# A change to a kernel

A Trainium2 kernel in Tile. Each change is traced through the code before it is run; then its result is given, and at the end why.

## The inputs

From the reference program:

~~~python
D_MODEL = 1024
BATCH = 1
SEQ = 2048
DEPTH = 1
EPS = 1e-6
HG_HEADS = 8
HG_DK = 128
HG_DV = 128
HG_KW = HG_HEADS * HG_DK
HG_WIDTH = HG_HEADS * HG_DV
HG_CHUNK = 64
M2_HEADDIM = 64
M2_WIDTH = D_MODEL
M2_HEADS = M2_WIDTH // M2_HEADDIM
M2_GROUPS = 2
M2_STATE = 128
M2_CONV = 4
M2_CHUNK = 128
M2_CONV_DIM = M2_WIDTH + 2 * M2_GROUPS * M2_STATE
MIX_WIDTH = HG_WIDTH + M2_WIDTH
IN_COLS = 2 * HG_KW + 2 * HG_WIDTH + M2_WIDTH + M2_CONV_DIM + M2_HEADS
kernel_name = "hymba_style_hgrn2_mamba2_hybrid"
_first_inputs = setup_inputs
_narrow_inputs = setup_inputs
~~~

The reference program's inputs, by name, type and shape:

~~~text
x: float32 [1, 2048, 1024]
norm_w: float32 [1, 1024]
w_in: float32 [1, 1024, 6672]
hg_lb_logits: float32 [2, 1024]
hg_norm_w: float32 [1, 1024]
m2_conv_w: float32 [1, 4, 1536]
m2_conv_b: float32 [1, 1536]
m2_dt_bias: float32 [1, 16]
m2_a_log: float32 [1, 16]
m2_d_skip: float32 [1, 16]
m2_norm_w: float32 [1, 1024]
w_out: float32 [1, 2048, 1024]
final_norm_w: float32 [1024]
~~~

## The kernel

This version passes the check below. Parts that the changes do not touch are left out, as marked.

~~~python
from contextlib import ExitStack
import concourse.bass as bass
import concourse.tile as tile
from concourse import mybir
from concourse._compat import with_exitstack
F32 = mybir.dt.float32
F32R = mybir.dt.float32r
I32 = mybir.dt.int32
AF = mybir.ActivationFunctionType
ALU = mybir.AluOpType
AX = mybir.AxisListType
PSUM = bass.MemoryType.PSUM
DRAM = bass.MemoryType.DRAM
P = 128
D = 1024
KT = D // P
S = 2048
TB = 512
NTB = S // TB
WIN = 128
NW = TB // WIN
HG = 8
M2H = 16
# ... lines 24 to 31 stand in the diff
    nc = tc.nc
    V, A, G, T = nc.vector, nc.scalar, nc.gpsimd, nc.tensor
    cp = ctx.enter_context(tc.tile_pool(name="cp", bufs=1))
    wp = ctx.enter_context(tc.tile_pool(name="wp", bufs=2))
    dp = ctx.enter_context(tc.tile_pool(name="dp", bufs=1, space=DRAM))
    pj = ctx.enter_context(tc.tile_pool(name="pj", bufs=2, space=PSUM))
    px = ctx.enter_context(tc.tile_pool(name="px", bufs=6, space=PSUM))
    def bank(name):
        return px.tile([P, TB], F32, tag="mx", name=name)
# ... lines 41 to 60 left out
    rsk = rows[32:48].rearrange("(c h) -> h c", h=2)
    mhalf = cp.tile([P, 1], F32, name="mhalf")
    G.memset(mhalf, -0.5)
# ... lines 64 to 82 stand in the diff
            state["next"] += 1
        return wtiles[i]
    def rstd_cols(r, ss, n):
        G.tensor_scalar(r, ss, 1.0 / n, EPS, ALU.mult, ALU.add)
        G.tensor_tensor(r, r, mhalf.broadcast_to([P, r.shape[-1]]), op=ALU.pow)
    def ss_cols(acc, ps, k=0, n=1):
        nw = acc.shape[-1] // P
        for w in range(nw):
            T.matmul(ps[:, 2 * w:2 * w + 2], lhsT=acc[:, w * P:(w + 1) * P], rhs=ones[:, 0:2],
                     start=(k == 0 and w == 0), stop=(k == n - 1 and w == nw - 1))
        return ps[:, 0:2 * nw].rearrange("p (w r) -> p w r", r=2)[:, :, 0]
    def sum_rows(acc, ps, k=0, n=1):
        T.matmul(ps, lhsT=ones, rhs=acc, start=(k == 0), stop=(k == n - 1))
    def rstd_rows(r, ps, n):
        A.activation(r, ps, AF.Sqrt, scale=1.0 / n, bias=epst)
# ... lines 98 to 104 stand in the diff
    md32 = cp.tile([P, 32], F32, name="md32")
    V.tensor_add(md32, ident[:, 0:32], ident[:, 32:64])
    for i in (2, 3):
# ... lines 108 to 110 left out
    for b in (2, 8):
        nb = 32 // b
        bm = cp.tile([P, nb], F32, name=f"bm{b}")
        V.tensor_reduce(bm, md32.rearrange("p (k r) -> p k r", r=b), axis=AX.X, op=ALU.add)
        bm4 = bm.rearrange("p (g j) -> p g j", j=4)
        m = cp.tile([P, nb // 4, 6, b], F32, name=f"mask{b}")
        for slot, blk in enumerate((0, 1, 2, 1, 0, 0)):
            V.tensor_copy(m[:, :, slot, :], bm4[:, :, blk].unsqueeze(2).broadcast_to([P, nb // 4, b]))
# ... lines 119 to 124 left out
    def lower_bounds():
        V.tensor_tensor(lmx, lbl[:, :, 0], lbl[:, :, 1], op=ALU.max)
        for r in range(2):
            V.tensor_tensor(le[:, :, r], lbl[:, :, r], lmx, op=ALU.subtract)
        A.activation(le, le, AF.Exp)
        V.tensor_tensor(lmx, le[:, :, 0], le[:, :, 1], op=ALU.add)
        V.reciprocal(lmx, lmx)
        V.tensor_tensor(lb, le[:, :, 0], lmx, op=ALU.mult)
        V.tensor_scalar(oml, lb, -1.0, 1.0, ALU.mult, ALU.add)
        A.activation(warm, le[:, 0, 0:1], AF.Sigmoid)
    atts = []
    for i in range(2):
        att = cp.tile([P, NW, P], F32, name=f"att{i}")
        V.memset(att, 0.0)
        atts.append(att)
    hgS = cp.tile([P, HG, P], F32, name="hgS")
    m2S = cp.tile([P, 8, P], F32, name="m2S")
    V.memset(hgS, 0.0)
    hist = cp.tile([P, 12, 3], F32, name="hist")
    V.memset(hist, 0.0)
    rstg = cp.tile([P, NTB, 2, NW], F32, name="rstg")
    V.memset(rstg, 1.0)
    rsx = cp.tile([P, NTB, NW], F32, name="rsx")
    wd = cp.tile([P, KT, 32], F32R, name="wd")
    wdr = cp.tile([P, KT, 16], F32, name="wdr")
    sel = cp.tile([32, 16], F32, name="sel")
    def m2_consts():
        G.memset(m2S, 0.0)
        nc.gpsimd.dma_start(rw, rows.partition_broadcast(P))
        for i in range(2):
            nc.gpsimd.dma_start(dsk[64 * i:64 * i + 64, :], rsk[i].partition_broadcast(64))
# ... lines 156 to 159 left out
    mix_d = [[dp.tile([P, TB], F32, name=f"mixd{e}_{t}") for t in range(NTB)] for e in range(16)]
    rg_d = [dp.tile([32, P], F32, name=f"rgd{t}") for t in range(2)]
    cs_d = [dp.tile([NW * M2H, P], F32, name=f"csd{t}") for t in range(NTB)]
    mid = ExitStack()
# ... lines 164 to 173 stand in the diff
        m = 1
        for z in shape:
            m *= z
        t = t[:, 0:m]
        if len(shape) == 1:
            return t
        names = "abcd"[:len(shape)]
# ... lines 181 to 193 stand in the diff
        V.tensor_copy(r, ssv)
        rstd_cols(r, r, D)
    raw_rs = {}
# ... lines 197 to 206 stand in the diff
                A.activation(sq, xs[k], AF.Square)
            V.scalar_tensor_tensor(hl[:, k, :], xs[k], nw[:, k:k + 1], hh[:, k, :].bitcast(F32),
                                   op0=ALU.mult, op1=ALU.subtract)
            if k:
                V.tensor_add(acc, acc, sq)
# ... lines 212 to 219 stand in the diff
        if tb not in raw_rs:
# ... lines 221 to 265 stand in the diff
            for k in range(2):
                kk = 2 * c + k
                V.scalar_tensor_tensor(xk[k], xk[k], nw[:, kk:kk + 1], rs, op0=ALU.mult, op1=ALU.mult)
# ... lines 269 to 275 stand in the diff
        if ps is None:
            ps = pj.tile([P, TB], F32, tag="pj", name=name)
        n = 0
        for a, b in ((wh, hh), (wl, hh), (wh, hl)):
            for k in range(KT):
                state["mm"] = T.matmul(ps, lhsT=a[:, k, :], rhs=b[:, k, :], start=(n == 0), stop=(n == 23))
                n += 1
        return ps
    def transpose4(dst_ps, src):
        for w in range(NW):
            T.transpose(dst_ps[:, w * P:(w + 1) * P], src[:, w * P:(w + 1) * P], ident)
    n64 = NW * M2H
    def dt_unit(tb, r):
        def p0():
            hh, hl = hts[tb]
            ps = pj.tile([P, TB], F32, tag="pj", name=f"dt{tb}")
            for n in range(2 * KT):
                T.matmul(ps[0:32, :], lhsT=wd[:, n % KT, :], rhs=(hh, hl)[n // KT][:, n % KT, :],
                         start=(n == 0), stop=(n == 2 * KT - 1))
            r["dT"] = slot("t3", [TB], f"dT{tb}")
            A.copy(r["dT"][0:32, :], ps[0:32, :])
        def st(nm, bufs=1):
            return mp.tile([P, NW, M2H], F32, tag=nm, bufs=bufs, name=f"{nm}{tb}")
        def m0():
            dT = r["dT"]
            pn = bank(f"dtn{tb}")
# ... lines 302 to 304 left out
            bc = lambda a: a.unsqueeze(1).broadcast_to([P, NW, M2H])
            xd, s_, s2, pl = st("xd"), st("ds"), st("ds2"), st("dpl")
            ua = mp.tile([P, NW + 1, M2H], F32, tag="du", bufs=1, name=f"du{tb}")
            u = ua[:, 0:NW, :]
            dt = st("dt", 2)
            V.tensor_tensor(xd, pn[:, :n64].rearrange("p (w h) -> p w h", h=M2H), bc(dtb), op=ALU.add)
# ... lines 311 to 313 left out
            A.activation(ua, ua, AF.Exp)
            V.tensor_scalar(s_, u, 2.0, None, ALU.add)
# ... lines 316 to 318 left out
            V.tensor_scalar(pl, s2, 2.0 / 17, 2.0 / 15, ALU.mult, ALU.add)
            for c in (13, 11, 9, 7, 5, 3, 1):
                V.tensor_tensor(pl, pl, s2, op=ALU.mult)
                V.tensor_scalar(pl, pl, 2.0 / c, None, ALU.add)
            V.tensor_tensor(pl, pl, s_, op=ALU.mult)
            V.scalar_tensor_tensor(dt, xd, 0.0, pl, op0=ALU.max, op1=ALU.add)
            a = st("xd")
            V.scalar_tensor_tensor(a, dt, -1.0, bc(ua[:, NW, :]), op0=ALU.mult, op1=ALU.mult)
            r["dt"], r["a"] = dt, a
        def m1():
            dt = r["dt"]
            pc = bank(f"cs{tb}")
# ... lines 331 to 333 left out
            cs, ecl, dec = st("cs", 2), st("ecl", 2), st("dec", 2)
            pcv = pc[:, 0:2 * n64].rearrange("p (z w h) -> p z w h", z=2, h=M2H)
            V.tensor_copy(cs, pcv[:, 0])
            V.tensor_tensor(dec, pcv[:, 1], cs, op=ALU.subtract)
            A.activation(ecl, pcv[:, 1], AF.Exp)
            A.activation(dec, dec, AF.Exp)
            V.tensor_tensor(dec, dec, dt, op=ALU.mult)
            pt = bank(f"cst{tb}")
            T.transpose(pt[0:n64, 0:P], cs.rearrange("p w h -> p (w h)"), ident)
            cst = mp.tile([n64, P], F32, tag="cst", bufs=1, name=f"cst{tb}")
            A.copy(cst, pt[0:n64, 0:P])
            nc.sync.dma_start(cs_d[tb], cst)
            r.update(cs=cs, ecl=ecl, dec=dec)
        return [p0], [(2, m0), (5, m1)]
    def conv_silu(ps, c, name, dst):
        u = slot("t3", [TB + 3], f"u_{name}")
        A.copy(u[:, 3:], ps)
        G.tensor_copy(u[:, 0:3], hist[:, c, :])
        G.tensor_copy(hist[:, c, :], u[:, TB:TB + 3])
        A.activation(dst, u[:, 3:], AF.Identity, bias=cb_[:, c:c + 1], scale=cw[:, c, 3:4])
        for j in (2, 1, 0):
            V.scalar_tensor_tensor(dst, u[:, j:j + TB], cw[:, c, j:j + 1], dst, op0=ALU.mult, op1=ALU.add)
        A.activation(u[:, 3:], dst, AF.Sigmoid)
        G.tensor_tensor(dst, dst, u[:, 3:], op=ALU.mult)
# ... lines 358 to 373 stand in the diff
        def m1():
            BT, CT = r["BT"], r["CT"]
            Bn, cbT = r["BC"][:, 0], r["BC"][:, 1]
            pc = bank(f"cb{nm}")
            for w in range(NW):
                sl = slice(w * P, (w + 1) * P)
                T.matmul(pc[:, sl], lhsT=BT[:, sl], rhs=CT[:, sl], start=True, stop=True)
            V.tensor_tensor(cbT, pc.rearrange("p (w t) -> p w t", w=NW),
# ... lines 382 to 472 stand in the diff
                G.tensor_tensor(sq["acc"], sq["acc"], t, op=ALU.add)
        def m3():
            ssv = ss_cols(sq["acc"], bank(f"mss{nm}"))
# ... lines 476 to 489 stand in the diff
                n = 0
                for a, b in ((hh, 0), (hh, 1), (hl, 0)):
                    for k in range(KT):
# ... lines 493 to 496 left out
            dst = rec[tb].rearrange("p w h e -> p w (h e)")
            if tb in raw_rs:
                for j in range(2):
                    w = 2 * i + j
                    A.activation(dst[:, w, :], ps[:, 256 * j:256 * j + 256], AF.Copy, scale=rsx[:, tb, w:w + 1])
# ... lines 502 to 513 stand in the diff
            A.activation(f, ps, AF.Sigmoid)
            if ps is not f:
                A.activation(k, ps, AF.Sigmoid, scale=-1.0)
            V.tensor_scalar(f, f, oml[:, hd:hd + 1], lb[:, hd:hd + 1], ALU.mult, ALU.add)
            V.tensor_scalar(k, k, oml[:, hd:hd + 1], None, ALU.mult)
            r["f"], r["k"] = f, k
        def pq():
# ... lines 521 to 533 stand in the diff
            k = r["k"]
            for w in range(NW):
                for j in range(4):
# ... lines 537 to 539 left out
        def m0():
# ... lines 541 to 543 left out
            qr = mvA[:, :, 0:32].rearrange("p w (g r) -> p w g r", r=2)
            qe, qo = qr[:, :, :, 0], qr[:, :, :, 1]
            qfo = mvA[:, :, 32:48]
# ... lines 547 to 553 stand in the diff
                V.tensor_tensor(mb16[:, :, :, 0:4, jj], g4(src), g4(fe), op=ALU.mult)
            r["tot"] = tot = mp.tile([P, 256], F32, tag="tot2", bufs=1, name=f"tot2_{nm}")
            f2 = f.rearrange("p (g r) -> p g r", r=2)
# ... lines 557 to 561 left out
            V.tensor_tensor(atq, pA[:, :, 0:32], md32.unsqueeze(1).broadcast_to([P, NW, 32]), op=ALU.mult)
            V.copy_predicated(atq.rearrange("p w (g r) -> p w g r", r=2)[:, :, :, 1],
                              maskPi.unsqueeze(1).broadcast_to([P, NW, 16]), pA[:, :, 32:48])
        def level(b):
# ... lines 566 to 570 left out
            tb_ = lambda j, n: tt[:, :, j].unsqueeze(2).broadcast_to([P, ng, n])
            V.tensor_tensor(mb[:, :, 4, :], mb[:, :, 3, :], tb_(2, b), op=ALU.mult)
            V.tensor_tensor(mb[:, :, 5:7, :], mb[:, :, 2:5:2, :],
                            tt[:, :, 1].unsqueeze(2).unsqueeze(3).broadcast_to([P, ng, 2, b]), op=ALU.mult)
# ... lines 575 to 581 stand in the diff
                A.copy(nx[:, :, :, 0, :], src[:, :, :, 0, :])
                V.tensor_tensor(nx[:, :, :, 1, :], src[:, :, :, 1, :],
                                t0.unsqueeze(3).broadcast_to([P, 16, 4, 2]), op=ALU.mult)
                V.tensor_tensor(nx[:, :, :, 2:4, :].rearrange("p g s j r -> p g s (j r)"),
# ... lines 586 to 592 stand in the diff
                V.tensor_tensor(nx[:, :, 2:4, :].rearrange("p g j r -> p g (j r)"),
                                mb[:, :, 5:7, :].rearrange("p g j r -> p g (j r)"), tb_(0, 16), op=ALU.mult)
            V.tensor_tensor(tt[:, :, 2], tt[:, :, 2], tt[:, :, 3], op=ALU.mult)
            V.tensor_tensor(tt[:, :, 1], tt[:, :, 1], tt[:, :, 2], op=ALU.mult)
            nt = mp.tile([P, ng], F32, tag=f"tot{4 * b}", bufs=1, name=f"tot{4 * b}_{nm}")
            V.tensor_tensor(nt, tt[:, :, 0], tt[:, :, 1], op=ALU.mult)
            kv = k.rearrange("p (g j r) -> p g j r", j=4, r=b)[:, :, 0:3, :]
            V.tensor_tensor(kv, kv, tt[:, :, 1:4].unsqueeze(3).broadcast_to([P, ng, 3, b]), op=ALU.mult)
# ... lines 601 to 603 left out
            for s0, s1, j0 in ((0, 3, 1), (3, 4, 3), (4, 6, 2)):
                n = s1 - s0
                mkk = masks[b][:, :, s0:s1, :].rearrange("p g s r -> p g (s r)")
                V.copy_predicated(
                    av[:, :, :, j0:j0 + n, :].rearrange("p w g s r -> p w g (s r)"),
                    mkk.unsqueeze(1).broadcast_to([P, NW, gq, n * b]),
                    pv5[:, :, :, s0:s1, :].rearrange("p w g s r -> p w g (s r)"))
        def m1():
# ... lines 612 to 619 stand in the diff
        def m3():
            tot, k, qa, att = r["tot"], r["k"], r["qa"], r["att"]
            ph = bank(f"H{nm}")
            ph2 = ph[:, 0:64].rearrange("p (y c) -> p y c", y=2)
            for w in range(NW):
                for i in range(2):
                    o, p0 = w * P + 64 * i, 64 * (w % 2) + 32 * i
                    T.matmul(ph2[p0:p0 + 32, w // 2, :], lhsT=k[:, o:o + 32], rhs=qa[:, o + 32:o + 64],
                             start=True, stop=True)
            t32 = tot.rearrange("p (g j) -> p g j", j=2)
            q32 = qa.rearrange("p (g j r) -> p g j r", j=2, r=32)
            k32 = k.rearrange("p (g j r) -> p g j r", j=2, r=32)
            b32 = lambda j: t32[:, :, j].unsqueeze(2).broadcast_to([P, 8, 32])
# ... lines 633 to 636 left out
            for a in range(2):
                for i in range(2):
                    A.copy(att[64 * i:64 * i + 32, a::2, 64 * i + 32:64 * i + 64],
                           ph2[64 * a + 32 * i:64 * a + 32 * i + 32, :, :])
        def m4():
            k, qa, att, t64 = r["k"], r["qa"], r["att"], r["t64"]
            ph = bank(f"G{nm}")
            ph2 = ph[:, 0:128].rearrange("p (y c) -> p y c", y=2)
            for w in range(NW):
                o, p0 = w * P, 64 * (w % 2)
                T.matmul(ph2[p0:p0 + 64, w // 2, :], lhsT=k[:, o:o + 64], rhs=qa[:, o + 64:o + 128],
                         start=True, stop=True)
            t64v = t64.rearrange("p (g j) -> p g j", j=2)
            q64 = qa.rearrange("p (g j r) -> p g j r", j=2, r=64)
            k64 = k.rearrange("p (g j r) -> p g j r", j=2, r=64)
            b64 = lambda j: t64v[:, :, j].unsqueeze(2).broadcast_to([P, NW, 64])
            V.tensor_tensor(k64[:, :, 0, :], k64[:, :, 0, :], b64(1), op=ALU.mult)
            V.tensor_tensor(q64[:, :, 1, :], q64[:, :, 1, :], b64(0), op=ALU.mult)
            r["tw"] = tw = mp.tile([P, NW], F32, tag="totw", bufs=1, name=f"totw_{nm}")
            V.tensor_tensor(tw, t64v[:, :, 0], t64v[:, :, 1], op=ALU.mult)
            for a in range(2):
                A.copy(att[0:64, a::2, 64:128], ph2[64 * a:64 * a + 64, :, :])
# ... lines 659 to 681 stand in the diff
            po = bank(f"o{nm}")
            for w in range(NW):
# ... lines 684 to 690 stand in the diff
            rr = mp.tile([P, NW], F32, tag="hr", bufs=2, name=f"hr{nm}")
            rstd_cols(rr, ss, P)
# ... lines 693 to 698 stand in the diff
            transpose4(poT, r["on"])
            V.scalar_tensor_tensor(sg, poT, hgn[:, hd:hd + 1], sg, op0=ALU.mult, op1=ALU.mult)
            nc.sync.dma_start(mix_d[hd][tb], sg)
        return [pf, pq, pg], list(zip(DUES, (m0, m1, m2, m3, m4, mk, m5, m6, m7)))
    pend = []
    count = {"p": 0}
    def flush(upto):
        while pend and pend[0][0] <= upto:
            pend.pop(0)[1]()
    def plan(stages, base, newest=False):
        pend.extend((base + due, m, -base if newest else base - (1 << 20)) for due, m in stages)
        pend.sort(key=lambda z: (z[0], z[2]))
# ... lines 711 to 714 left out
    def run(unit, hooks={}, newest=False):
        ps, ms = unit
        plan(ms, count["p"], newest)
        for i, p in enumerate(ps):
# ... lines 719 to 790 stand in the diff
            T.transpose(pt[0:32, 0:P], rstg.rearrange("p a g w -> p (a g w)"), ident)
            rgs = mp.tile([32, P], F32, tag="cst", bufs=1, name=f"rgs{half}")
# ... lines 793 to 828 stand in the diff
        raw = wp.tile([P, KT, P], F32, tag="raw", bufs=3, name=f"wor{e}")
        nc.sync.dma_start(raw, wout[e])
        hi = pool.tile([P, KT, P], F32R, tag="wh", bufs=bufs, name=f"woh{e}")
        lo = pool.tile([P, KT, P], F32R, tag="wl", bufs=bufs, name=f"wol{e}")
        A.copy(hi, raw)
        V.tensor_sub(lo, raw, hi.bitcast(F32))
        wos[e] = (hi, lo)
    mixes, rgbs, xos = {}, {}, {}
    HB = TB // 2
    blocks = [(tb, 0, TB) for tb in range(NTB - 1)] + [(NTB - 1, 0, HB), (NTB - 1, HB, HB)]
    LAST = len(blocks) - 1
    def mix_get(bl, e, lo=V):
        tb, c0, n = blocks[bl]
        cs_ = slice(c0, c0 + n)
        if bl == 0 and e < 4 and bl not in xos:
            mr = wp.tile([P, 2, TB], F32, tag="raw", bufs=3, name=f"mr{bl}_{e}")
        else:
            mr = o1.tile([P, 2, TB], F32, tag="mr", bufs=2, name=f"mr{bl}_{e}")
        for i in range(2):
            nc.sync.dma_start(mr[:, i, 0:n], mix_d[e + i][tb][:, cs_])
        if e >= 8:
            if e in (8, 12) and c0 == 0:
                rgb = o1.tile([P, NW, P], F32, tag="rgb", bufs=2, name=f"rgb{tb}_{e}")
                r0 = (tb * 2 + (e - 8) // 4) * NW
                nc.sync.dma_start(rgb, rg_d[tb // 2][r0:r0 + NW, :].partition_broadcast(P))
# ... lines 854 to 857 left out
        mh = wp.tile([P, 2, TB], F32R, tag="wh", bufs=5, name=f"mh{bl}_{e}")
        ml = wp.tile([P, 2, TB], F32R, tag="wl", bufs=5, name=f"ml{bl}_{e}")
        A.copy(mh[:, :, 0:n], mr[:, :, 0:n])
        lo.tensor_tensor(ml[:, :, 0:n], mr[:, :, 0:n], mh[:, :, 0:n].bitcast(F32), op=ALU.subtract)
        for i in range(2):
            mixes[bl, e + i] = (mh[:, i, 0:n], ml[:, i, 0:n])
    def out_mm(bl, e, ds_):
        wh, wl = wos[e]
        mh, ml = mixes[bl, e]
        for d in ds_:
            for n, (a, b) in enumerate(((wh, mh), (wl, mh), (wh, ml))):
                T.matmul(pss[d], lhsT=a[:, d, :], rhs=b, start=(e == 0 and n == 0), stop=(e == 15 and n == 2))
    def acc_bank(bl, d):
        ps = pj.tile([P, TB], F32, tag="pj", name=f"po{bl}_{d}") if d < 2 else bank(f"po{bl}_{d}")
# ... lines 872 to 888 left out
    def finish_a(bl):
        n = blocks[bl][2]
        sum_rows(accs[bl], bks[bl])
        rs = op.tile([P, TB], F32, tag="ors", bufs=1, name=f"ors{bl}")[:, 0:n]
        rstd_rows(rs, bks[bl], D)
        accs[bl] = rs
    def finish_b(bl):
        tb, c0, n = blocks[bl]
        rs, xo = accs[bl], xos[bl]
# ... lines 898 to 901 left out
    for bl, (tb, c0, n) in enumerate(blocks):
# ... lines 903 to 926 left out
        for d in range(KT):
# ... lines 928 to 931 left out
            sq = wp.tile([P, 2, TB], F32, tag="raw", bufs=3, name=f"osq{bl}_{d}")[:, 0, 0:n]
            A.activation(sq, xo[:, d, :], AF.Square)
            V.tensor_add(accs[bl], accs[bl], sq)
    ps = pss[0]
    for d in range(KT):
        V.tensor_tensor(xo[:, d, :], pss[d], xo[:, d, :], op=ALU.add)
        sq = wp.tile([P, 2, TB], F32, tag="raw", bufs=3, name=f"osqz_{d}")[:, 0, 0:HB]
# ... lines 939 to 946 left out
    rs = op.tile([P, TB], F32, tag="ors", bufs=1, name="orsz")[:, 0:HB]
    A.copy(rs, ps)
    for eng, q, d0, d1 in ((V, nc.sync, 0, 3), (G, nc.scalar, 6, 8), (V, nc.scalar, 3, 6)):
        src = rs if eng is G else ps
# ... lines 951 to 953 left out
def kernel(x, norm_w, w_in, hg_lb_logits, hg_norm_w, m2_conv_w, m2_conv_b, m2_dt_bias,
# ... lines 955 to 960 left out
    xT = c(x[0].reshape(NTB, TB, KT, P).transpose(0, 3, 2, 1))
# ... lines 962 to 980 left out
    args = [nc.dram_tensor(n, a.shape, mybir.dt.from_np(a.dtype), kind="ExternalInput").ap()
            for n, a in arrays.items()]
    args.append(nc.dram_tensor("outT", (NTB, P, KT, TB), F32, kind="ExternalOutput").ap())
# ... lines 984 to 988 left out
~~~

## The check

Each version is built for the chip and then run in the instruction-level simulator with its race detector on. The run must end, and the outputs must be finite and agree with the reference within bounds. A version can fail by a data race, a semaphore race, a deadlock, NaN or inf, wrong values, a read of memory that it has not written, or a refusal by the build. The simulator fills memory that was never written with NaN and refuses most reads of bytes that still belong to an earlier tile. Tile gives a tile its slot at its first write; tiles of one tag take their slots in the order in which the code first writes them, while other ready work may be reordered; a deadlock over slots is found when the kernel is built. The race detector takes semaphore waits and drains, with what follows from them, as order. Queue order serves between TensorE's matmuls and transposes, except in the row-tile case below; on another engine it does not order a compute instruction's write after an earlier compute instruction's read, whatever the distance. It also counts as data races, when nothing orders them, two engines on one PSUM bank and 32-partition quadrant, reads included; two matmuls from different row tiles of one tiling mode into one bank and quadrant; and two Pool instructions in which different Q7 cores both read or both write the same 16 partitions, the cores being counted from each operand's start partition. A wait on an engine's compute instruction covers its earlier compute instructions. Most reads of SBUF or PSUM bytes last written under another tensor's name are refused, padding included.

## Change 1, to the kernel above

~~~diff
--- before.py
+++ after.py
@@ -24,8 +24,9 @@
 EPS = 1e-6
 NCT = 52
 PRE = 3
-MDUES = (3, 5, 6)
-M0DUES = (4, 5, 6)
+NS = 15
+NB = 7
+MDUES = (1, 3, 4, 6, 7)
 DUES = (3, 4, 5, 6, 7, 8, 9, 10, 11)
 @with_exitstack
 def hybrid_layer(ctx, tc, xT, wt, wdt, wout, small, rows, out):
@@ -64,19 +65,33 @@
     epst = cp.tile([P, 1], F32, name="epst")
     G.memset(epst, EPS)
     worder = []
-    wpos = {}
     wtiles = {}
-    state = {"next": 0, "att": 0, "k": 0}
+    state = {"next": 0, "mm": None}
+    whd = [dp.tile([P, KT, P], F32, name=f"whd{c}") for c in range(NCT)]
+    wld = [dp.tile([P, KT, P], F32, name=f"wld{c}") for c in range(NCT)]
+    unsaved = []
+    def w_save(keep):
+        while len(unsaved) > keep:
+            c, hi, lo = unsaved.pop(0)
+            nc.sync.dma_start(whd[c], hi.bitcast(F32))
+            nc.sync.dma_start(wld[c], lo.bitcast(F32))
     def w_emit(i, eng=nc.sync):
-        c = worder[i]
-        raw = wp.tile([P, KT, P], F32, tag="raw", bufs=3, name=f"wr{i}")
+        tb, c = worder[i]
         hi = wp.tile([P, KT, P], F32R, tag="wh", bufs=5, name=f"wh{i}")
         lo = wp.tile([P, KT, P], F32R, tag="wl", bufs=5, name=f"wl{i}")
+        wtiles[i] = (hi, lo)
+        if tb:
+            w_save(0)
+            nc.sync.dma_start(hi.bitcast(F32), whd[c])
+            state["wdma"] = nc.sync.dma_start(lo.bitcast(F32), wld[c])
+            return
+        raw = wp.tile([P, KT, P], F32, tag="raw", bufs=3, name=f"wr{i}")
         for z in ([slice(0, 2), slice(2, 8)] if i == 0 else [slice(0, 8)]):
             state["wdma"] = eng.dma_start(raw[:, z], wt[c][:, z])
             A.copy(hi[:, z], raw[:, z])
             (G if i in (1, 2) or c >= 32 else V).tensor_tensor(lo[:, z], raw[:, z], hi[:, z].bitcast(F32), op=ALU.subtract)
-        wtiles[i] = (hi, lo)
+        unsaved.append((c, hi, lo))
+        w_save(1)
     def w_get(i):
         while state["next"] < min(len(worder), i + PRE):
             w_emit(state["next"])
@@ -98,7 +113,8 @@
         V.reciprocal(r, r)
     def bcast_cols(r, pool, ps, name):
         n = r.shape[-1]
-        dg = pool.tile([P, NW, P], F32, tag="dg", bufs=1, name=f"dg_{name}")
+        dg = wp.tile([P, KT, P], F32, tag="raw", bufs=3, name=f"dg_{name}") if pool is None else pool.tile(
+            [P, NW, P], F32, tag="dg", bufs=1, name=f"dg_{name}")
         for w in range(n):
             V.tensor_scalar(dg[:, w, :], ident, r[:, w:w + 1], None, ALU.mult)
         T.matmul(ps, lhsT=ones, rhs=dg[:, 0:n, :].rearrange("p w t -> p (w t)"), start=True, stop=True)
@@ -164,10 +180,7 @@
     mp = mid.enter_context(tc.tile_pool(name="mp", bufs=2, side="right"))
     hstack = ExitStack()
     hp = hstack.enter_context(tc.tile_pool(name="hp", bufs=2))
-    KB2 = 512
-    SLOTS = {"t1": (KB2, 2), "t2": (KB2, 2), "t3": (768, 2), "t4": (KB2, 3), "t5": (KB2, 2), "t6": (KB2, 1),
-             "t7": (KB2, 1), "t8": (KB2, 1), "t9": (KB2, 2), "ta": (KB2, 2), "mb2": (896, 1), "mb8": (896, 1),
-             "csb": (1024, 2), "BC": (1024, 2), "ecsT": (KB2, 2)}
+    SLOTS = {"s": (512, NS), "b": (1024, NB), "t3": (768, 2)}
     def slot(tag, shape, name):
         n, bufs = SLOTS[tag]
         t = mp.tile([P, n], F32, tag=tag, bufs=bufs, name=name)
@@ -181,13 +194,13 @@
         return t.rearrange(f"p ({' '.join(names)}) -> p {' '.join(names)}",
                            **{c: v for c, v in zip(names[1:], shape[1:])})
     hts = {}
-    def first_load(tb, tags):
+    def first_load(tb):
         xs = []
-        for tag in tags:
-            k, n = len(xs), SLOTS[tag][0] // TB
-            t = slot(tag, [n, TB], f"x{tb}_{k}")
-            nc.sync.dma_start(t, xT[tb, :, k:k + n, :])
-            xs += [t[:, i, :] for i in range(n)]
+        for c in range(4):
+            t = slot("b", [2, TB], f"x{tb}_{c}")
+            for i in range(2):
+                nc.sync.dma_start(t[:, i, :], xT[tb, :, 2 * c + i, :])
+                xs.append(t[:, i, :])
         return xs
     def x_rstd(tb, ssv):
         r = rsx[:, tb, :]
@@ -197,10 +210,10 @@
     def prep_raw(tb, xs):
         hh = hp.tile([P, KT, TB], F32R, tag="hh", name=f"hr{tb}")
         hl = hp.tile([P, KT, TB], F32R, tag="hl", name=f"lr{tb}")
-        acc = hp.tile([P, TB], F32, tag="pacc", bufs=1, name=f"pacc{tb}")
+        acc = slot("s", [TB], f"pacc{tb}")
         for k in range(KT):
             done = A.activation(hh[:, k, :], xs[k], AF.Copy, scale=nw[:, k:k + 1])
-            sq = acc if k == 0 else slot(("t9", "mb2", "mb8")[k % 3], [TB], f"sq{tb}_{k}")
+            sq = acc if k == 0 else slot("s", [TB], f"sq{tb}_{k}")
             if k < 4:
                 G.tensor_tensor(sq, xs[k], xs[k], op=ALU.mult)
             else:
@@ -212,8 +225,8 @@
         hts[tb] = (hh, hl)
         x_rstd(tb, ss_cols(acc, bank(f"ss{tb}")))
         ps = bank(f"hb{tb}")
-        bcast_cols(rsx[:, tb, :], hp, ps, f"hr{tb}")
-        raw_rs[tb] = slot("ta", [TB], f"rawrs{tb}")
+        bcast_cols(rsx[:, tb, :], None, ps, f"hr{tb}")
+        raw_rs[tb] = slot("s", [TB], f"rawrs{tb}")
         A.copy(raw_rs[tb], ps)
         return done.ins
     def scaled(tb, ps, dst):
@@ -221,45 +234,39 @@
             return ps
         V.tensor_tensor(dst, ps, raw_rs[tb], op=ALU.mult)
         return dst
-    def stats(tb, xs=None):
-        acc = hp.tile([P, TB], F32, tag="pacc", bufs=1, name=f"pacc{tb}")
-        if xs is not None:
-            for k in range(KT):
-                if k == 0:
-                    A.activation(acc, xs[k], AF.Square)
-                    continue
-                sq = slot("t9", [TB], f"sq{tb}_{k}")
-                A.activation(sq, xs[k], AF.Square)
-                V.tensor_add(acc, acc, sq)
-        else:
-            for c in range(4):
-                xr = wp.tile([P, 2, TB], F32, tag="raw", bufs=3, name=f"xa{tb}_{c}")
-                nc.sync.dma_start(xr, xT[tb, :, 2 * c:2 * c + 2, :])
-                A.activation(xr, xr, AF.Square)
-                if c == 0:
-                    V.tensor_add(acc, xr[:, 0, :], xr[:, 1, :])
+    def stats(tb):
+        box = {}
+        def part(c):
+            if c == 0:
+                box["acc"] = slot("s", [TB], f"pacc{tb}")
+            acc = box["acc"]
+            xr = wp.tile([P, 2, TB], F32, tag="raw", bufs=3, name=f"xa{tb}_{c}")
+            nc.sync.dma_start(xr, xT[tb, :, 2 * c:2 * c + 2, :])
+            A.activation(xr, xr, AF.Square)
+            if c == 0:
+                V.tensor_add(acc, xr[:, 0, :], xr[:, 1, :])
+            else:
+                for k in range(2):
+                    V.tensor_add(acc, acc, xr[:, k, :])
+            if c == 3:
+                x_rstd(tb, ss_cols(acc, bank(f"ss{tb}")))
+        return [lambda c=c: part(c) for c in range(4)]
+    def prep(tb, xs=None):
+        box = {}
+        def part(c):
+            if c == 0:
+                if xs is None:
+                    ps = bank(f"hb{tb}")
+                    bcast_cols(rsx[:, tb, :], None, ps, f"h{tb}")
+                    box["rs"] = slot("s", [TB], f"prs{tb}")
+                    A.copy(box["rs"], ps)
                 else:
-                    for k in range(2):
-                        V.tensor_add(acc, acc, xr[:, k, :])
-        finish = lambda: x_rstd(tb, ss_cols(acc, bank(f"ss{tb}")))
-        if xs is not None:
-            return finish
-        finish()
-    def after_w():
-        return tc.issue_after(state["wdma"].ins) if "wdma" in state else ExitStack()
-    def prep(tb, xs=None):
-        raw_rs.pop(tb, None)
-        ps = bank(f"hb{tb}")
-        bcast_cols(rsx[:, tb, :], hp, ps, f"h{tb}")
-        rs = hp.tile([P, TB], F32, tag="pacc", bufs=1, name=f"prs{tb}")
-        A.copy(rs, ps)
-        hh = hp.tile([P, KT, TB], F32R, tag="hh", name=f"hh{tb}")
-        hl = hp.tile([P, KT, TB], F32R, tag="hl", name=f"hl{tb}")
-        for c in range(4):
+                    box["rs"] = raw_rs[tb]
+                box["h"] = tuple(hp.tile([P, KT, TB], F32R, tag=t, name=f"{t}{tb}") for t in ("hh", "hl"))
+            rs, (hh, hl) = box["rs"], box["h"]
             if xs is None:
                 xr = wp.tile([P, 2, TB], F32, tag="raw", bufs=3, name=f"xb{tb}_{c}")
-                with after_w():
-                    nc.sync.dma_start(xr, xT[tb, :, 2 * c:2 * c + 2, :])
+                nc.sync.dma_start(xr, xT[tb, :, 2 * c:2 * c + 2, :])
                 xk = [xr[:, 0, :], xr[:, 1, :]]
             else:
                 xk = xs[2 * c:2 * c + 2]
@@ -269,7 +276,13 @@
                 A.copy(hh[:, kk, :], xk[k])
                 E = V if kk % 2 else G
                 E.tensor_tensor(hl[:, kk, :], xk[k], hh[:, kk, :].bitcast(F32), op=ALU.subtract)
-        hts[tb] = (hh, hl)
+            if c == 3:
+                new_hts[tb] = (hh, hl)
+        return [lambda c=c: part(c) for c in range(4)]
+    new_hts = {}
+    def use(tb):
+        raw_rs.pop(tb, None)
+        hts[tb] = new_hts[tb]
     def proj(h, w, name, ps=None):
         hh, hl = h
         wh, wl = w
@@ -358,16 +371,16 @@
     def bc_unit(tb, g, ws, r):
         nm = f"{g}_{tb}"
         def p0():
-            r["BT"] = slot("t5", [TB], f"BT{nm}")
+            r["BT"] = slot("s", [TB], f"BT{nm}")
             conv_silu(proj(hts[tb], w_get(ws[0]), f"pB{nm}"), 8 + g, f"B{nm}", r["BT"])
         def p1():
-            r["CT"] = slot("t4", [TB], f"CT{nm}")
+            r["CT"] = slot("s", [TB], f"CT{nm}")
             conv_silu(proj(hts[tb], w_get(ws[1]), f"pC{nm}"), 10 + g, f"C{nm}", r["CT"])
         def m0():
             BT, CT = r["BT"], r["CT"]
             pB = bank(f"tB{nm}")
             transpose4(pB, BT)
-            BC = slot("BC", [2, NW, P], f"BC{nm}")
+            BC = slot("b", [2, NW, P], f"BC{nm}")
             Bn = BC[:, 0]
             A.copy(Bn.rearrange("p w n -> p (w n)"), pB)
             r["BC"] = BC
@@ -382,91 +395,84 @@
                             triu.unsqueeze(1).broadcast_to([P, NW, P]), op=ALU.mult)
             r["Bn"], r["cb"] = Bn, cbT
         return [p0, p1], [(3, m0), (4, m1)]
-    def m2_decay(tb, ct, dts, cbT):
-        nm = f"{ct}_{tb}"
-        h0 = 2 * ct
-        csb = slot("csb", [NW, 2, P], f"csb{nm}")
-        src = cs_d[tb].rearrange("(w h) t -> w h t", h=M2H)[:, h0:h0 + 2, :]
-        nc.sync.dma_start(csb, src.partition_broadcast(P))
-        ecs = slot("ecsT", [NW, P], f"ecs{nm}")
-        for i in range(2):
-            nc.sync.dma_start(ecs[64 * i:64 * i + 64], src[:, i, :].partition_broadcast(64))
-        A.activation(ecs, ecs, AF.Exp)
-        for w in range(NW):
-            for i in range(2):
-                V.tensor_scalar(csb[:, w, i, :], csb[:, w, i, :], dts["cs"][:, w, h0 + i:h0 + i + 1],
-                                0.0, ALU.subtract, ALU.min)
-        csf = csb.rearrange("p w h t -> p (w h t)")
-        A.activation(csf, csf, AF.Exp)
-        V.tensor_tensor(csb, csb, cbT.unsqueeze(2).broadcast_to([P, NW, 2, P]), op=ALU.mult)
-        return csb, ecs
-    def m2_unit(tb, g, c, ws, bcs, dts_, sq, carry, last, r):
+    def m2_unit(tb, g, c, ws, bcs, dts, sq, r):
         ct = 4 * g + c
-        bc = bcs[tb]
+        bc = bcs
         nm = f"{ct}_{tb}"
         h0 = 2 * ct
         v4 = lambda a: a.rearrange("p (w h e) -> p w h e", w=NW, h=2)
         sc = lambda a: a[:, :, h0:h0 + 2].unsqueeze(3).broadcast_to([P, NW, 2, 64])
-        dts = dts_[tb]
         def p0():
-            r["xs"] = slot("t1", [TB], f"xs{nm}")
+            r["xs"] = slot("s", [TB], f"xs{nm}")
             conv_silu(proj(hts[tb], w_get(ws[0]), f"px{nm}"), ct, f"x{nm}", r["xs"])
         def p1():
             pz = proj(hts[tb], w_get(ws[1]), f"pz{nm}")
-            r["sz"] = sz = slot("t2", [TB], f"sz{nm}")
+            r["sz"] = sz = slot("s", [TB], f"sz{nm}")
             A.activation(sz, pz, AF.Sigmoid)
             V.tensor_tensor(sz, pz, sz, op=ALU.mult)
+        def ml():
+            r["csb"] = csb = slot("b", [NW, 2, P], f"csb{nm}")
+            src = cs_d[tb].rearrange("(w h) t -> w h t", h=M2H)[:, h0:h0 + 2, :]
+            nc.sync.dma_start(csb, src.partition_broadcast(P))
+            r["ecs"] = ecs = slot("s", [NW, P], f"ecs{nm}")
+            for i in range(2):
+                nc.sync.dma_start(ecs[64 * i:64 * i + 64], src[:, i, :].partition_broadcast(64))
         def md():
-            r["dcy"][tb] = m2_decay(tb, ct, dts, bc["cb"])
+            csb, ecs = r["csb"], r["ecs"]
+            for w in range(NW):
+                for i in range(2):
+                    V.tensor_scalar(csb[:, w, i, :], csb[:, w, i, :], dts["cs"][:, w, h0 + i:h0 + i + 1],
+                                    0.0, ALU.subtract, ALU.min)
+            A.activation(ecs, ecs, AF.Exp)
+            csf = csb.rearrange("p w h t -> p (w h t)")
+            A.activation(csf, csf, AF.Exp)
+            V.tensor_tensor(csb, csb, bc["cb"].unsqueeze(2).broadcast_to([P, NW, 2, P]), op=ALU.mult)
         def m0():
             pxn = bank(f"xn{nm}")
             transpose4(pxn, r["xs"])
-            r["xdt"] = xn = slot(("t6", "t7")[tb % 2], [TB], f"xn{nm}")
+            r["xdt"] = xn = slot("s", [TB], f"xn{nm}")
             A.copy(xn, pxn)
-            r["xdc"] = xdc = slot(("mb2", "mb8")[tb % 2], [TB], f"xdc{nm}")
+            r["xdc"] = xdc = slot("s", [TB], f"xdc{nm}")
             V.tensor_tensor(v4(xdc), v4(xn), sc(dts["dec"]), op=ALU.mult)
             V.tensor_tensor(v4(xn), v4(xn), sc(dts["dt"]), op=ALU.mult)
+        def advance(dst, prev, w):
+            for i in range(2):
+                sl = slice(i * 64, i * 64 + 64)
+                V.scalar_tensor_tensor(dst[:, sl], prev[:, sl], dts["ecl"][:, w, h0 + i:h0 + i + 1],
+                                       r["pS"][:, w * P + i * 64:w * P + i * 64 + 64], op0=ALU.mult, op1=ALU.add)
         def m1():
-            xdc, xdt = r["xdc"], r["xdt"]
-            csb, _ = r["dcy"][tb]
-            pS = bank(f"S{nm}")
+            xdc, xdt, csb = r["xdc"], r["xdt"], r["csb"]
+            r["pS"] = pS = bank(f"S{nm}")
             for w in range(NW):
                 sl = slice(w * P, (w + 1) * P)
                 T.matmul(pS[:, sl], lhsT=bc["Bn"][:, w, :], rhs=xdc[:, sl], start=True, stop=True)
-            St = slot("t9", [NW, P], f"mS{nm}")
-            prevs = [carry["S"]]
-            for w in range(NW):
-                dst = m2S[:, ct, :] if (w == NW - 1 and last) else St[:, w, :]
-                for i in range(2):
-                    sl = slice(i * 64, i * 64 + 64)
-                    V.scalar_tensor_tensor(dst[:, sl], prevs[w][:, sl], dts["ecl"][:, w, h0 + i:h0 + i + 1],
-                                           pS[:, w * P + i * 64:w * P + i * 64 + 64],
-                                           op0=ALU.mult, op1=ALU.add)
-                prevs.append(dst)
-            carry["S"] = prevs[NW]
-            r["prevs"] = prevs
+            St = slot("s", [NW - 1, P], f"mS{nm}")
+            r["prevs"] = prevs = [m2S[:, ct, :]]
+            for w in range(NW - 1):
+                advance(St[:, w, :], prevs[w], w)
+                prevs.append(St[:, w, :])
             pd = bank(f"yd{nm}")
             for w in range(NW):
                 for i in range(2):
                     T.matmul(pd[64 * i:64 * i + 64, w * P:(w + 1) * P],
                              lhsT=xdt[:, w * P + i * 64:w * P + i * 64 + 64], rhs=csb[:, w, i, :],
                              start=True, stop=True)
-            r["y"] = y = slot("t8", [TB], f"y{nm}")
+            r["y"] = y = slot("s", [TB], f"y{nm}")
             V.scalar_tensor_tensor(y, r["xs"], dsk[:, ct:ct + 1], pd, op0=ALU.mult, op1=ALU.add)
         def m2():
-            y, prevs = r["y"], r["prevs"]
-            _, ecs = r["dcy"][tb]
+            y, prevs, ecs = r["y"], r["prevs"], r["ecs"]
             po = bank(f"yo{nm}")
             for w in range(NW):
                 sl = slice(w * P, (w + 1) * P)
                 T.matmul(po[:, sl], lhsT=prevs[w], rhs=bc["CT"][:, sl], start=True, stop=True)
             t = ecs.rearrange("p w t -> p (w t)")
             V.tensor_tensor(t, po, t, op=ALU.mult)
+            advance(m2S[:, ct, :], prevs[NW - 1], NW - 1)
             V.tensor_tensor(y, y, t, op=ALU.add)
             V.tensor_tensor(y, y, r["sz"], op=ALU.mult)
             nc.sync.dma_start(mix_d[8 + ct][tb], y)
             if c == 0:
-                sq["acc"] = slot("ta", [TB], f"sqa{nm}")
+                sq["acc"] = slot("s", [TB], f"sqa{nm}")
                 A.activation(sq["acc"], y, AF.Square)
             else:
                 A.activation(t, y, AF.Square)
@@ -476,14 +482,14 @@
             ss = mp.tile([P, NW], F32, tag="mss", bufs=2, name=f"mss{nm}")
             V.tensor_copy(ss, ssv)
             rstd_cols(rstg[:, tb, g, :], ss, 512)
-        return [p0, p1], [(3, md)] + list(zip(M0DUES if ct == 0 else MDUES, (m0, m1, m2))) + ([(9, m3)] if c == 3 else [])
+        return [p0, p1], list(zip(MDUES, (ml, md, m0, m1, m2))) + ([(9, m3)] if c == 3 else [])
     NQ = 4 * NW
     def v_step(tb, pr, i, ws, rec):
         def p0():
             hh, hl = hts[tb]
             wv = [w_get(z) for z in ws]
             if i == 0:
-                rec[tb] = slot(("csb", "BC")[pr % 2], [NW, 2, P], f"v{pr}_{tb}")
+                rec[tb] = slot("b", [NW, 2, P], f"v{pr}_{tb}")
             ps = pj.tile([P, TB], F32, tag="pj", name=f"pv{pr}_{tb}_{i}")
             for j in range(2):
                 w = 2 * i + j
@@ -502,12 +508,11 @@
             else:
                 A.copy(dst[:, 2 * i:2 * i + 2, :].rearrange("p w c -> p (w c)"), ps)
         return [p0], []
-    def hg_unit(tb, hd, ws, vrec, carry, last, r):
+    def hg_unit(tb, hd, ws, vrec, r):
         nm = f"{hd}_{tb}"
         by32 = lambda a: a.rearrange("p (w t) -> p w t", t=32)
         def pf():
-            f, k = slot("t1", [TB], f"f{nm}"), slot(("t2", "t2", "t5")[state["k"] % 3], [TB], f"k{nm}")
-            state["k"] += 1
+            f, k = slot("s", [TB], f"f{nm}"), slot("s", [TB], f"k{nm}")
             ps = scaled(tb, proj(hts[tb], w_get(ws[0]), f"pf{nm}"), f)
             if ps is f:
                 A.activation(k, ps, AF.Sigmoid, scale=-1.0)
@@ -521,13 +526,13 @@
             r["mvA"] = mvA = slot("t3", [NQ, 48], f"mvA{nm}")
             ps = proj(hts[tb], w_get(ws[1]), f"pq{nm}")
             mq = mvA[:, :, 0:32]
-            ps = scaled(tb, ps, slot("t9", [TB], f"qr{nm}") if tb in raw_rs else None)
+            ps = scaled(tb, ps, slot("s", [TB], f"qr{nm}") if tb in raw_rs else None)
             A.activation(mq, by32(ps), AF.Sigmoid)
             V.tensor_tensor(mq, by32(ps), mq, op=ALU.mult)
         def pg():
             ps = proj(hts[tb], w_get(ws[2]), f"pg{nm}", bank(f"pg{nm}") if tb in raw_rs else None)
-            ps = scaled(tb, ps, slot("t9", [TB], f"gr{nm}") if tb in raw_rs else None)
-            r["sg"] = sg = slot("t4", [TB], f"sg{nm}")
+            ps = scaled(tb, ps, slot("s", [TB], f"gr{nm}") if tb in raw_rs else None)
+            r["sg"] = sg = slot("s", [TB], f"sg{nm}")
             A.activation(sg, ps, AF.Sigmoid)
             V.tensor_tensor(sg, ps, sg, op=ALU.mult)
         def quarters(ps, cols):
@@ -547,7 +552,7 @@
             V.tensor_tensor(qfo, qo, fo, op=ALU.mult)
             psA = bank(f"A{nm}")
             quarters(psA, lambda Q: mvA[:, Q, :])
-            r["MB2"] = MB2 = slot("mb2", [64, 7, 2], f"MB2_{nm}")
+            r["MB2"] = MB2 = slot("b", [64, 7, 2], f"MB2_{nm}")
             mb16 = MB2.rearrange("p (w g) s r -> p w g s r", g=4)
             g4 = lambda a: a.rearrange("p w (g j) -> p w g j", j=4)
             for jj, src in ((0, qe), (1, qfo)):
@@ -575,7 +580,7 @@
             ps = bank(f"B{b}_{nm}")
             quarters(ps, lambda Q: mb[:, Q * gq:(Q + 1) * gq, 1:7, :].rearrange("p g s r -> p g (s r)"))
             if b == 2:
-                r["MB8"] = MB8 = slot("mb8", [16, 7, 8], f"MB8_{nm}")
+                r["MB8"] = MB8 = slot("b", [16, 7, 8], f"MB8_{nm}")
                 nx = MB8[:, :, 0:4, :].rearrange("p g s (j r) -> p g s j r", r=2)
                 src = mb.rearrange("p (g s) j r -> p g s j r", s=4)
                 t0 = tot.rearrange("p (g s j) -> p g s j", s=4, j=4)[:, :, :, 0]
@@ -586,7 +591,7 @@
                                 src[:, :, :, 5:7, :].rearrange("p g s j r -> p g s (j r)"),
                                 t0.unsqueeze(3).broadcast_to([P, 16, 4, 4]), op=ALU.mult)
             else:
-                r["qa"] = slot(("t7", "t6")[tb % 2], [TB], f"qa{nm}")
+                r["qa"] = slot("s", [TB], f"qa{nm}")
                 nx = r["qa"].rearrange("p (g j r) -> p g j r", j=4, r=8)
                 A.copy(nx[:, :, 0, :], mb[:, :, 0, :])
                 V.tensor_tensor(nx[:, :, 1, :], mb[:, :, 1, :], tb_(0, 8), op=ALU.mult)
@@ -612,8 +617,7 @@
             level(2)
         def m2():
             level(8)
-            r["att"] = att = atts[state["att"] % 2]
-            state["att"] += 1
+            r["att"] = att = atts[hd % 2]
             for j in range(4):
                 qs = slice(32 * j, 32 * j + 32)
                 G.tensor_copy(att[qs, :, qs], r["atq"][qs])
@@ -659,23 +663,24 @@
         def mk():
             pk = bank(f"kT{nm}")
             transpose4(pk, r["k"])
-            r["kn"] = slot("t8", [TB], f"kn{nm}")
+            r["kn"] = slot("s", [TB], f"kn{nm}")
             A.copy(r["kn"], pk)
         def m5():
-            kn, tw = r["kn"], r["tw"]
+            kn = r["kn"]
             v = vrec[tb][:, :, hd % 2, :]
             pS = bank(f"hS{nm}")
             for w in range(NW):
                 sl = slice(w * P, (w + 1) * P)
                 T.matmul(pS[:, sl], lhsT=kn[:, sl], rhs=v[:, w, :], start=True, stop=True)
-            St = slot("t9", [NW, P], f"hSt{nm}")
-            r["prevs"] = prevs = [carry["S"]]
-            for w in range(NW):
-                dst = hgS[:, hd, :] if (w == NW - 1 and last) else St[:, w, :]
-                V.scalar_tensor_tensor(dst, prevs[w], tw[:, w:w + 1], pS[:, w * P:(w + 1) * P],
-                                       op0=ALU.mult, op1=ALU.add)
-                prevs.append(dst)
-            carry["S"] = prevs[NW]
+            r["pS"] = pS
+            St = slot("s", [NW - 1, P], f"hSt{nm}")
+            r["prevs"] = prevs = [hgS[:, hd, :]]
+            for w in range(NW - 1):
+                advance(St[:, w, :], w)
+                prevs.append(St[:, w, :])
+        def advance(dst, w):
+            V.scalar_tensor_tensor(dst, r["prevs"][w], r["tw"][:, w:w + 1], r["pS"][:, w * P:(w + 1) * P],
+                                   op0=ALU.mult, op1=ALU.add)
         def m6():
             qa, att, prevs = r["qa"], r["att"], r["prevs"]
             v = vrec[tb][:, :, hd % 2, :]
@@ -684,7 +689,7 @@
                 sl = slice(w * P, (w + 1) * P)
                 T.matmul(po[:, sl], lhsT=att[:, w, :], rhs=v[:, w, :], start=True, stop=False)
                 T.matmul(po[:, sl], lhsT=qa[:, sl], rhs=prevs[w], start=False, stop=True)
-            on = slot("ta", [TB], f"on{nm}")
+            on = slot("s", [TB], f"on{nm}")
             ss = mp.tile([P, NW], F32, tag="hss", bufs=2, name=f"hss{nm}")
             A.activation(on, po, AF.Square)
             V.tensor_reduce(ss, on.rearrange("p (w e) -> p w e", w=NW), axis=AX.X, op=ALU.add)
@@ -693,6 +698,7 @@
             r["on"] = on2 = on
             V.tensor_tensor(on2.rearrange("p (w e) -> p w e", w=NW), po.rearrange("p (w e) -> p w e", w=NW),
                             rr.unsqueeze(2).broadcast_to([P, NW, P]), op=ALU.mult)
+            advance(hgS[:, hd, :], NW - 1)
         def m7():
             sg = r["sg"]
             poT = bank(f"oT{nm}")
@@ -719,72 +725,9 @@
             step(p)
             if i in hooks:
                 hooks[i]()
-    wslot = {}
-    def need(half, c):
-        key = (half, c)
-        if key not in wslot:
-            wslot[key] = len(worder)
-            worder.append(c)
-        return wslot[key]
-    hrec = {}
-    def hg_phase(half, pairs):
-        out_ = []
-        t0, t1 = 2 * half, 2 * half + 1
-        def rec(pr):
-            return hrec.setdefault((half, pr), {})
-        def units(hd):
-            carry = {"S": hgS[:, hd, :]}
-            ws = [need(half, c) for c in (8 + hd, hd, 24 + hd)]
-            return [(hg_unit, (tb, hd, ws, rec(hd // 2), carry, tb == t1, {})) for tb in (t0, t1)]
-        def vs(pr):
-            ws = [need(half, 16 + 2 * pr + i) for i in range(2)]
-            return [(v_step, (tb, pr, i, ws, rec(pr))) for tb in (t0, t1) for i in range(2)]
-        for pr in pairs:
-            a = units(2 * pr)
-            nxt = pr + 1 if pr + 1 in pairs else None
-            if pr == pairs[0]:
-                v = vs(pr)
-                out_ += [a[0], v[0], v[1], a[1], v[2], v[3]]
-                b = units(2 * pr + 1)
-                v = vs(nxt) if nxt else []
-                out_ += [b[0]] + v[0:2] + [b[1]] + v[2:4]
-            else:
-                v = vs(nxt) if nxt else None
-                b = units(2 * pr + 1)
-                for i, u in enumerate(a + b):
-                    out_.append(u)
-                    if v:
-                        out_.append(v[i])
-            if half == 0 and pr in (1, 2):
-                out_.append((stats, (pr + 1,)))
-        if half == 0 and 3 in pairs:
-            out_ = out_[:-1] + [(prep, (t0 + 2,))] + out_[-1:] + [(prep, (t1 + 2,))]
-        return out_
-    def m2_phase(half):
-        out_ = []
-        t0, t1 = tbs = (2 * half, 2 * half + 1)
-        dts = {tb: {} for tb in tbs}
-        for g in range(2):
-            ws = [need(half, 48 + g), need(half, 50 + g)]
-            bcs, sq = {tb: {} for tb in tbs}, {tb: {} for tb in tbs}
-            units = {}
-            for c in range(4):
-                ct = 4 * g + c
-                w2 = [need(half, 40 + ct), need(half, 32 + ct)]
-                carry = {"S": m2S[:, ct, :]}
-                dcy = {}
-                for tb in tbs:
-                    units[c, tb] = (m2_unit, (tb, g, c, w2, bcs, dts, sq[tb], carry, tb == t1, {"dcy": dcy}))
-            pre = {tb: ([(dt_unit, (tb, dts[tb]))] if g == 0 else []) + [(bc_unit, (tb, g, ws, bcs[tb]))]
-                   for tb in tbs}
-            if g == 0:
-                out_ += pre[t0] + [units[0, t0]] + pre[t1] + [units[0, t1]]
-            else:
-                out_ += pre[t0] + pre[t1] + [units[0, t0], units[0, t1]]
-            out_ += [units[1, t0], units[1, t1]]
-            out_ += [units[2, t0], units[2, t1], units[3, t0], units[3, t1]]
-        out_.append((rg_store, (half,)))
-        return out_
+    def need(tb, c):
+        worder.append((tb, c))
+        return len(worder) - 1
     def rg_store(half):
         def m0():
             pt = bank(f"rgt{half}")
@@ -793,36 +736,85 @@
             A.copy(rgs, pt[0:32, 0:P])
             nc.sync.dma_start(rg_d[half], rgs)
         return [], [(8, m0)]
-    jobs = hg_phase(0, (0,)) + m2_phase(0) + hg_phase(0, (1, 2, 3)) + hg_phase(1, (0, 1, 2, 3)) + m2_phase(1)
+    def block_jobs(tb):
+        out_ = []
+        dts, vrec, bcs, sq = {}, {}, {}, {}
+        add = lambda fn, *args: out_.append((fn, args))
+        def H(hd):
+            add(hg_unit, tb, hd, [need(tb, c) for c in (8 + hd, hd, 24 + hd)], vrec.setdefault(hd // 2, {}), {})
+        def VV(pr):
+            ws = [need(tb, 16 + 2 * pr + i) for i in range(2)]
+            for i in range(2):
+                add(v_step, tb, pr, i, ws, vrec.setdefault(pr, {}))
+        def B(g):
+            add(bc_unit, tb, g, [need(tb, 48 + g), need(tb, 50 + g)], bcs.setdefault(g, {}))
+        def M(ct):
+            add(m2_unit, tb, ct // 4, ct % 4, [need(tb, 40 + ct), need(tb, 32 + ct)], bcs.setdefault(ct // 4, {}),
+                dts, sq.setdefault(ct // 4, {}), {})
+        def call(f):
+            add(None, f)
+        if tb == 0:
+            H(0)
+            VV(0)
+            call(lambda: use(0))
+        else:
+            call(lambda: use(tb))
+            VV(0)
+        add(dt_unit, tb, dts)
+        if tb:
+            H(0)
+        B(0)
+        M(0)
+        H(1)
+        M(1)
+        VV(1)
+        H(2)
+        M(2)
+        H(3)
+        M(3)
+        VV(2)
+        nxt = stats(tb + 1) if tb + 1 < NTB else [lambda: None] * 4
+        call(nxt[0])
+        H(4)
+        call(nxt[1])
+        B(1)
+        call(nxt[2])
+        M(4)
+        call(nxt[3])
+        H(5)
+        nxt = prep(tb + 1) if tb + 1 < NTB else [lambda: None] * 4
+        M(5)
+        call(nxt[0])
+        VV(3)
+        call(nxt[1])
+        H(6)
+        call(nxt[2])
+        M(6)
+        call(nxt[3])
+        H(7)
+        M(7)
+        if tb % 2:
+            add(rg_store, tb // 2)
+        return out_
+    jobs = [j for tb in range(NTB) for j in block_jobs(tb)]
     w_emit(0, nc.scalar)
     state["next"] = 1
-    x0 = first_load(0, ("t1", "t1", "t2", "t2", "t4", "t4", "t7", "t8"))
+    x0 = first_load(0)
     with tc.issue_after(prep_raw(0, x0)):
         lower_bounds()
     w_get(0)
-    x1 = first_load(1, ("BC", "BC", "ecsT", "ecsT", "t5", "t6"))
-    def again():
-        prep(0)
+    again = prep(0, x0)
+    def consts():
         with tc.issue_after(state["mm"].ins):
             m2_consts()
-    late = []
-    def second():
-        late[0]()
-        prep(1, x1)
-    HOOKS = {0: {0: lambda: late.append(stats(1, x1)), 2: second}, 3: {2: again}}
+    HOOKS = {0: {1: again[0], 2: again[1]}, 1: {0: again[2]}, 2: {0: again[3]}}
     for i, (fn, args) in enumerate(jobs):
-        if fn in (stats, prep):
-            fn(*args)
+        if fn is None:
+            args[0]()
             continue
-        if fn is v_step:
-            continue
-        unit = fn(*args)
-        for g_, a_ in jobs[i + 1:i + 3]:
-            if g_ is v_step:
-                unit[0].insert(len(unit[0]) - (i > 0), g_(*a_)[0][0])
-            else:
-                break
-        run(unit, HOOKS.get(i, {}), fn is hg_unit and 1 < args[1] < 6)
+        run(fn(*args), HOOKS.get(i, {}))
+        if i == 0:
+            consts()
     hstack.close()
     wos = {}
     def wo_get(e, pool, bufs):
~~~

### Trace

1. Hunks in order.
- Constants: `M0DUES` goes; `NS`, `NB` and `MDUES = (1, 3, 4, 6, 7)` come in.
- Weights: 104 DRAM tiles `whd`/`wld`. `w_save` writes split weights out, and `w_emit` reloads them for `tb > 0`.
- `bcast_cols`: with `pool is None` the scratch is tag `raw`.
- `SLOTS`: the named tags become `s` (512 x 15), `b` (1024 x 7) and `t3` (768 x 2).
- `first_load`, `prep_raw`: use `b` and `s`.
- `stats`, `prep`: four parts each; `use` switches `hts`.
- `bc_unit`, `m2_unit`: `m2_decay` is split into `ml` (loads from `cs_d`, due 1) and `md` (due 3). The last state update moves to `m2`, and bank `pS` is held until then.
- `v_step`, `hg_unit`: slots renamed; the last state update moves to `m6`.
- Schedule: half-sequence phases become `block_jobs(tb)`, and the hooks change.

2. Space in `mp` slots. Before, 2048-byte slots: t1 2, t2 2, t4 3, t5 2, t6, t7 and t8 one each, t9 2, ta 2, ecsT 2, which is 18, or 36864 bytes. Then mb2 and mb8 7168, csb and BC 16384, t3 6144: total 66560. Now: 15 x 2048 = 30720, 7 x 4096 = 28672, 6144: total 65536. `hp` also drops `pacc` and its `dg`. Space shrinks.

3. Weight store and reload. At `tb == 0` each emit appends `(c, hi, lo)` and `w_save(1)` writes all but the newest. The first emit with `tb = 1` runs `w_save(0)` before its reload, so every `whd[c]` is written before it is read in code order, and Tile tracks that dependency. A block uses c = 0..51: 8+hd, hd, 24+hd, 16+2pr+i, 32+ct, 40+ct, 48+g, 50+g, so all 52 are covered. The DMA views both sides as F32 with no cast, legal on SP.

4. `bcast_cols` scratch. The new tile is `[P, KT, P]`, 1024 elements, the same size as the other `raw` tiles. Only `dg[:, 0:4, :]` is written, and only that is read. Closed by `dg[:, 0:n, :]`.

5. Start of block 0. `prep_raw` fills `hts[0]` and `raw_rs[0]`. Parts 0 and 1 of `again` run as hooks 1 and 2 of job 0, part 2 after job 1, part 3 after job 2. Job 3 is `use(0)`, reading `new_hts[0]`, which part 3 has set. Does V still need the raw form? Both `v_step` projections run before `use(0)` and scale by `rsx`, so they are consistent. `hh` has two slots: hr0 and hh0. hh1 is written late in block 0, after hr0's last read.

6. State updates. `m1` of an M unit reads `m2S[:, ct, :]` as `prevs[0]`; `m2` issues the four `po` matmuls and then `advance(m2S...)`. The write after read crosses engines and Tile orders it. St holds three windows and `prevs` has four entries, w = 0..3. The hg form is the same with `hgS`. The local `advance` in `hg_unit` is bound before any stage runs.

7. Held banks. An hg `pS` lives from due 9 to due 10 and an M `pS` from 6 to 7. With H units about five steps apart, roughly one of each is held, plus one or two working banks, against six `mx` banks. Each bank belongs to one tile.

8. `s` pressure at a middle point, H at bases 0 and 5, M at 3 and 8, step 10, inside the first H's `m6`. First H: sg, qa, St, on (4). Second H: k, sg (2). M at 3: sz, ecs, St, y (4). M at 8: xs, sz, ecs (3). CT and the square sum (2). That makes 15 of 15. It is tight; the exact interleave rests on `step`, whose lines are left out, so this stays a possible deadlock only.

9. Stage order for `cs_d`. The only writer is `nc.sync.dma_start(cs_d[tb], cst)` in `dt_unit`'s `m1`, planned as `(5, m1)`. The reader was in `md` at due 3; now `ml` reads it at due 1. Is the writer always emitted first? `plan` uses base `count["p"]`, and `flush` pops in order of due time. Bases for blocks 1 to 3, with b at the dt unit: dt takes one step, H(0) three, B(0) two, so M(0) has base b+6 and `ml` is due b+7. The writer is due b+5, so the order holds.

10. The same count for block 0, whose job order differs: H(0) has base 0 and takes 3 steps; the two v_steps have bases 3 and 4; `use(0)` takes none; dt has base 5 and takes 1; B(0) has base 6 and takes 2; M(0) has base 8. The writer `m1` is due 5 + 5 = 10. M(0)'s `ml` is due 8 + 1 = 9. `pend.sort` puts 9 ahead of 10, and `while pend and pend[0][0] <= upto` pops from the front. `ml` for M(0) is therefore emitted before `m1` of the dt unit.

11. Could the left-out `step` repair that? Both stages share one list sorted by due time, and the writer is called from nowhere else. Flushing before or after the p call moves both alike, so with `step` counting one per p the reader stays first. In the old order the load sat in `md`, due 3 after a unit base of dt+3, hence dt+6 against dt+5; that margin is now dt+4 against dt+5.

12. Consequence. `nc.sync.dma_start(csb, src.partition_broadcast(P))` and the two `ecs` loads read `cs_d[0]`, a DRAM tile of `dp` with no write traced before them. Tile derives dependencies from trace order, so it makes the later write wait for this read rather than the reverse. The DMA meets bytes that no instruction has written, on every schedule. Any NaN would appear afterwards, in `csb`, `ecs` and `mix_d[8][0]`.

13. Other readers in `md`. `dts["cs"]` is set at 10 and `md` of M(0) is due 11; `bc["cb"]` comes from B(0)'s `m1`, base 6 + 4 = 10. Both are in time. M(1) comes after H(1), base 13, so its `ml` at 14 is in time as well. Only ct = 0 of block 0 is hit.

14. Weighing. The early load of `cs_d[0]` is certain from the printed due times and comes near the start of the run. The full `s` tag is only a possibility. Forecast: the first failure is a read of never-written memory in M(0)'s `ml` at block 0, possibly reported already when the kernel is built.

Verdict before the run: it reads memory that it has not written, or goes out of bounds (chance of passing: 5 in 100).

### Result

The version produced NaN or inf.

~~~text
NonfiniteError: csd0_295 has 131072 nan elements, 100%
~~~

## Trying a fix

Step 10 found it: "csd0" is `cs_d[0]`, and 131072 is the broadcast read for `csb`, 128 x 4 x 2 x 128. The writer must be emitted before `ml`; advancing dt's `m1` keeps the change's early load and leaves the order of `s` and `b` slots alone.

~~~diff
--- before.py
+++ after.py
@@ -358,5 +358,5 @@
             nc.sync.dma_start(cs_d[tb], cst)
             r.update(cs=cs, ecl=ecl, dec=dec)
-        return [p0], [(2, m0), (5, m1)]
+        return [p0], [(2, m0), (3, m1)]
     def conv_silu(ps, c, name, dst):
         u = slot("t3", [TB + 3], f"u_{name}")
~~~

In block 0 the writer is now due 5 + 3 = 8 against the reader's 9; in later blocks b+3 against b+7. `m0` at 2 still comes first. Only the order of `mx` banks and small decay tiles moves: at b+3 the older `m6` and `m2` have already finished with their `pS`. No space is added. A race or slot fault hidden until now remains the main risk. Chance of passing: 71 in 100.

The patched version passed the check.

The run confirms that due 3 for dt's `m1` puts the store before the load and, over all four blocks, that no slot fault or race hidden behind it shows; the patched version was not run on a chip. It cures the fault and keeps `ml` at due 1, giving up two steps between dt's `m0` and `m1`. By the printed sort, due 2 for `ml` would also put the store first (not run): 10 against 10, dt's older base first.

## Why change 1 failed

The deciding rule comes from the code: `plan` sorts by due time, then by base, and `flush` emits in that order. Trace order then fixes which of store and load comes first, and Tile's dependencies follow it; a later store can only be ordered behind the load.

A chip would be harmed too (not run): the loads would fetch whatever DRAM held, giving ct 0 wrong decays in block 0.

Before the change, the load's place in `md`, at due 3, kept it behind the store.

The trace in hindsight. The trace had the cause right, but the result was classed as NaN, not as the forecast read of unwritten memory. Steps 9 and 10 decided it, and they hold.

Step 12 is false in "Any NaN would appear afterwards, in `csb`": the message reports the source tile.

Step 7 is false in "H units about five steps apart": in block 0 their bases are 0, 10, 17, 22, 29, 36, 43 and 48, so the gaps are 10, 7, 5, 7, 7, 7 and 5.

Step 8's possible deadlock over tag `s` does not occur in the patched version, which keeps `NS = 15` and builds. Steps 8 and 11 leaned on the left-out body of `step`; the runs agree with step 11.

To carry over. When stages with due times are split or units reordered, recompute base plus due for each writer and reader of a tile, in DRAM or on chip, in every block order, the first block's separately, and require the writer to sort before the reader.
